# Sample-query broadcast on the tensor engine: split float32r operands in place of one fp32 matmul

A Trainium2 kernel in raw Bass, reviewed for correctness before it was run.

## The reference

~~~python
import jax, jax.numpy as jnp
from jax import lax
import numpy as np
D_MODEL = 1024
BATCH = 1
SEQ = 512
DEPTH = 1
DEC_BATCH = 8
DEC_SEQ = 1
PAST_LEN = 256
PAGE_SIZE = 128
BRANCH_W = 512
CONV_W = BRANCH_W
CONV_K = 3
SB_HEADS = 8
SB_HEAD_DIM = 64
SB_W = SB_HEADS * SB_HEAD_DIM
SB_BIAS_INIT = -6.0
X_HEADS = 4
X_HEAD_DIM = 128
X_W = X_HEADS * X_HEAD_DIM
N_MEM = 256
N_BRANCH = 3
Q_BLOCK = 128
N_GROUPS = 4
EXPERTS_PER_GROUP = 8
N_EXPERTS = N_GROUPS * EXPERTS_PER_GROUP
TOP_K = 2
D_EXPERT = 512
MOE_BLOCK = 128
EPS = 1e-6
SPLIT_SIZES = (CONV_W, CONV_W, CONV_W, SB_W, SB_W, SB_W, X_W, N_BRANCH * D_MODEL)
SPLIT_POINTS = tuple(int(i) for i in np.cumsum(SPLIT_SIZES)[:-1])
D_IN = sum(SPLIT_SIZES)
kernel_name = 'hybrid_conv_stickbreak_memxattn_hmoe_step'
def rms_norm(x, g):
    xf = x.astype(jnp.float32)
    y = xf * lax.rsqrt(jnp.mean(xf * xf, axis=-1, keepdims=True) + EPS)
    return y.astype(x.dtype) * g
def mixer_inputs(x, norm1, w_in, q_norm):
    B, T, _ = x.shape
    u_in, c_gate, b_gate, q, k, v, qx, gate_logits = jnp.split(
        rms_norm(x, norm1) @ w_in, SPLIT_POINTS, axis=-1)
    sb = lambda t: t.reshape(B, T, SB_HEADS, SB_HEAD_DIM)
    qx = rms_norm(qx.reshape(B, T, X_HEADS, X_HEAD_DIM), q_norm)
    return c_gate * u_in, b_gate, sb(q), sb(k), sb(v), qx, gate_logits
def causal_conv(u_ext, w):
    T = u_ext.shape[1] - (CONV_K - 1)
    out = u_ext[:, 0:T] * w[0]
    for j in range(1, CONV_K):
        out = out + u_ext[:, j:j + T] * w[j]
    return out
def stick_breaking(q, k, v, sb_bias, q_pos, k_pos):
    z = jnp.einsum('bqhd,bkhd->bhqk', q, k, preferred_element_type=jnp.float32) * (SB_HEAD_DIM ** -0.5)
    z = z + sb_bias.astype(jnp.float32)[None, :, None, None]
    causal = k_pos[None, :] < q_pos[:, None]
    log_keep = jnp.where(causal, jax.nn.log_sigmoid(-z), 0.0)
    log_a = jax.nn.log_sigmoid(z) + lax.cumsum(log_keep, axis=3, reverse=True) - log_keep
    a = jnp.where(causal, jnp.exp(log_a), 0.0)
    return jnp.einsum('bhqk,bkhd->bqhd', a, v.astype(jnp.float32)).astype(v.dtype)
def stick_breaking_prompt(q, k, v, sb_bias):
    B, S, H, d = q.shape
    nb = S // Q_BLOCK
    qb = q.reshape(B, nb, Q_BLOCK, H, d).swapaxes(0, 1)
    pos = jnp.arange(S)
    out = lax.map(lambda a: stick_breaking(a[0], k, v, sb_bias, a[1], pos),
                  (qb, pos.reshape(nb, Q_BLOCK)))
    return out.swapaxes(0, 1).reshape(B, S, H, d)
def memory_kv(mem, mem_norm, w_mem_kv, k_norm):
    B, M, _ = mem.shape
    mk, mv = jnp.split(rms_norm(mem, mem_norm) @ w_mem_kv, 2, axis=-1)
    mk = rms_norm(mk.reshape(B, M, X_HEADS, X_HEAD_DIM), k_norm)
    return mk, mv.reshape(B, M, X_HEADS, X_HEAD_DIM)
def cross_attend(qx, mk, mv):
    s = jnp.einsum('bthd,bmhd->bhtm', qx, mk, preferred_element_type=jnp.float32) * (X_HEAD_DIM ** -0.5)
    p = jax.nn.softmax(s, axis=-1).astype(mv.dtype)
    return jnp.einsum('bhtm,bmhd->bthd', p, mv)
def grouped_experts(hf, expert, gate, w1, w3, w2):
    T, K = expert.shape
    n = T * K
    e_flat = expert.reshape(-1).astype(jnp.int32)
    tok = jnp.repeat(jnp.arange(T), K)
    order = jnp.argsort(e_flat * n + jnp.arange(n))
    e_sorted = e_flat[order]
    tok_sorted = tok[order]
    counts = jnp.bincount(e_flat, length=N_EXPERTS)
    starts = jnp.cumsum(counts) - counts
    padded = (counts + MOE_BLOCK - 1) // MOE_BLOCK * MOE_BLOCK
    ends = jnp.cumsum(padded)
    dest = (ends - padded)[e_sorted] + jnp.arange(n) - starts[e_sorted]
    n_blocks = -(-(n + N_EXPERTS * (MOE_BLOCK - 1)) // MOE_BLOCK)
    buf = jnp.zeros((n_blocks * MOE_BLOCK, hf.shape[1]), hf.dtype).at[dest].set(hf[tok_sorted])
    block_e = jnp.clip(jnp.searchsorted(ends, jnp.arange(n_blocks) * MOE_BLOCK, side='right'),
                       0, N_EXPERTS - 1)
    def run_block(a):
        xb, e = a
        return (jax.nn.silu(xb @ w1[e]) * (xb @ w3[e])) @ w2[e]
    ybuf = lax.map(run_block, (buf.reshape(n_blocks, MOE_BLOCK, -1), block_e)).reshape(n_blocks * MOE_BLOCK, -1)
    y_sorted = ybuf[dest] * gate.reshape(-1)[order][:, None].astype(hf.dtype)
    return jnp.zeros((T, ybuf.shape[1]), hf.dtype).at[tok_sorted].add(y_sorted)
def hier_moe(h, w_group, b_group, w_router, b_router, w1, w3, w2):
    shp = h.shape
    hf = h.reshape(-1, shp[-1])
    T = hf.shape[0]
    g_logits = (hf @ w_group + b_group).astype(jnp.float32)
    g_prob = jax.nn.softmax(g_logits, axis=-1)
    g_idx = jnp.argmax(g_logits, axis=-1)
    e_logits = (hf @ w_router + b_router).astype(jnp.float32).reshape(T, N_GROUPS, EXPERTS_PER_GROUP)
    e_in = jnp.take_along_axis(e_logits, g_idx[:, None, None], axis=1)[:, 0]
    top_v, top_i = lax.top_k(e_in, TOP_K)
    gate = jax.nn.softmax(top_v, axis=-1) * jnp.take_along_axis(g_prob, g_idx[:, None], axis=1)
    expert = g_idx[:, None] * EXPERTS_PER_GROUP + top_i
    return grouped_experts(hf, expert, gate, w1, w3, w2).reshape(shp)
def merge_and_ffn(x, y_conv, y_sb, y_x, gate_logits, w_branch, w_o, norm2,
                  w_group, b_group, w_router, b_router, w1, w3, w2):
    B, T, _ = x.shape
    ys = jnp.stack([y_conv, y_sb.reshape(B, T, SB_W), y_x.reshape(B, T, X_W)], axis=2)
    branch = jnp.einsum('btgc,gcd->btgd', ys, w_branch)
    gates = jax.nn.sigmoid(gate_logits.reshape(B, T, N_BRANCH, D_MODEL))
    x1 = x + jnp.sum(gates * branch, axis=2) @ w_o
    return x1 + hier_moe(rms_norm(x1, norm2), w_group, b_group, w_router, b_router, w1, w3, w2)
def setup_inputs(seed: int = 0) -> dict:
    key = jax.random.key(seed)
    ks = jax.random.split(key, 32)
    n_pages = PAST_LEN // PAGE_SIZE
    n_phys = (DEC_BATCH * n_pages * 5) // 4
    nrm = lambda k, shape, s: jax.random.normal(k, shape, jnp.float32) * s
    page_table = jax.random.permutation(ks[7], n_phys)[:DEC_BATCH * n_pages].reshape(
        DEC_BATCH, n_pages).astype(jnp.int32)
    return {
        'x_prompt': nrm(ks[0], (BATCH, SEQ, D_MODEL), 1.0),
        'x_sample': nrm(ks[1], (DEC_BATCH, DEC_SEQ, D_MODEL), 1.0),
        'mem_prompt': nrm(ks[2], (BATCH, N_MEM, D_MODEL), 1.0),
        'cache_k': nrm(ks[3], (n_phys, PAGE_SIZE, SB_HEADS, SB_HEAD_DIM), 1.0),
        'cache_v': nrm(ks[4], (n_phys, PAGE_SIZE, SB_HEADS, SB_HEAD_DIM), 1.0),
        'cache_mem_k': nrm(ks[5], (DEC_BATCH, N_MEM, X_HEADS, X_HEAD_DIM), 1.0),
        'cache_mem_v': nrm(ks[6], (DEC_BATCH, N_MEM, X_HEADS, X_HEAD_DIM), 1.0),
        'state_conv': nrm(ks[8], (DEC_BATCH, CONV_K - 1, CONV_W), 1.0),
        'page_table': page_table,
        'norm1': 1.0 + nrm(ks[9], (D_MODEL,), 0.02),
        'w_in': nrm(ks[10], (D_MODEL, D_IN), D_MODEL ** -0.5),
        'conv_w': nrm(ks[11], (CONV_K, CONV_W), CONV_K ** -0.5),
        'sb_bias': SB_BIAS_INIT + nrm(ks[26], (SB_HEADS,), 0.1),
        'mem_norm': 1.0 + nrm(ks[12], (D_MODEL,), 0.02),
        'w_mem_kv': nrm(ks[13], (D_MODEL, 2 * X_W), D_MODEL ** -0.5),
        'q_norm': 1.0 + nrm(ks[14], (X_HEAD_DIM,), 0.02),
        'k_norm': 1.0 + nrm(ks[15], (X_HEAD_DIM,), 0.02),
        'w_branch': nrm(ks[16], (N_BRANCH, BRANCH_W, D_MODEL), BRANCH_W ** -0.5),
        'w_o': nrm(ks[17], (D_MODEL, D_MODEL), D_MODEL ** -0.5),
        'norm2': 1.0 + nrm(ks[18], (D_MODEL,), 0.02),
        'w_group': nrm(ks[19], (D_MODEL, N_GROUPS), D_MODEL ** -0.5),
        'b_group': nrm(ks[20], (N_GROUPS,), 0.01),
        'w_router': nrm(ks[21], (D_MODEL, N_EXPERTS), D_MODEL ** -0.5),
        'b_router': nrm(ks[22], (N_EXPERTS,), 0.01),
        'w1': nrm(ks[23], (N_EXPERTS, D_MODEL, D_EXPERT), D_MODEL ** -0.5),
        'w3': nrm(ks[24], (N_EXPERTS, D_MODEL, D_EXPERT), D_MODEL ** -0.5),
        'w2': nrm(ks[25], (N_EXPERTS, D_EXPERT, D_MODEL), D_EXPERT ** -0.5),
    }
def reference(x_prompt, x_sample, mem_prompt, cache_k, cache_v, cache_mem_k, cache_mem_v,
              state_conv, page_table, norm1, w_in, conv_w, sb_bias, mem_norm, w_mem_kv, q_norm, k_norm,
              w_branch, w_o, norm2, w_group, b_group, w_router, b_router, w1, w3, w2):
    moe = (w_group, b_group, w_router, b_router, w1, w3, w2)
    u_p, bg_p, q_p, k_p, v_p, qx_p, gl_p = mixer_inputs(x_prompt, norm1, w_in, q_norm)
    y_conv_p = bg_p * causal_conv(jnp.pad(u_p, ((0, 0), (CONV_K - 1, 0), (0, 0))), conv_w)
    conv_prompt = u_p[:, -(CONV_K - 1):]
    y_sb_p = stick_breaking_prompt(q_p, k_p, v_p, sb_bias)
    mem_k_p, mem_v_p = memory_kv(mem_prompt, mem_norm, w_mem_kv, k_norm)
    y_x_p = cross_attend(qx_p, mem_k_p, mem_v_p)
    y_prompt = merge_and_ffn(x_prompt, y_conv_p, y_sb_p, y_x_p, gl_p, w_branch, w_o, norm2, *moe)
    n_batch, dec_seq = x_sample.shape[0], x_sample.shape[1]
    past = page_table.shape[1] * PAGE_SIZE
    u_s, bg_s, q_s, k_s, v_s, qx_s, gl_s = mixer_inputs(x_sample, norm1, w_in, q_norm)
    u_ext = jnp.concatenate([state_conv.astype(u_s.dtype), u_s], axis=1)
    y_conv_s = bg_s * causal_conv(u_ext, conv_w)
    conv_sample = u_ext[:, -(CONV_K - 1):]
    k_all = jnp.concatenate([cache_k[page_table].reshape(n_batch, past, SB_HEADS, SB_HEAD_DIM), k_s], axis=1)
    v_all = jnp.concatenate([cache_v[page_table].reshape(n_batch, past, SB_HEADS, SB_HEAD_DIM), v_s], axis=1)
    y_sb_s = stick_breaking(q_s, k_all, v_all, sb_bias, past + jnp.arange(dec_seq), jnp.arange(past + dec_seq))
    y_x_s = cross_attend(qx_s, cache_mem_k, cache_mem_v)
    y_sample = merge_and_ffn(x_sample, y_conv_s, y_sb_s, y_x_s, gl_s, w_branch, w_o, norm2, *moe)
    return (y_prompt, y_sample, k_p, v_p, conv_prompt, mem_k_p, mem_v_p, k_s, v_s, conv_sample)
_drawn_inputs = setup_inputs
def setup_inputs(seed=0):
    import zlib
    import numpy as np
    out = dict(_drawn_inputs(seed))
    spreads = {}
    factors = {'sb_bias': 6.983,
     'mem_norm': 2.895,
     'q_norm': 8.0,
     'k_norm': 2.808,
     'b_group': 17.731,
     'b_router': 7.229}
    for name, (base, spread) in spreads.items():
        noise = np.random.default_rng([zlib.crc32(name.encode()), seed]).standard_normal(out[name].shape)
        drawn = base * np.exp(spread * noise) if base else spread * noise
        out[name] = __import__('jax').numpy.asarray(drawn.astype(out[name].dtype))
    for name, factor in factors.items():
        out[name] = (out[name] * factor).astype(out[name].dtype)
    return out
~~~

## The kernel before

This version passed the check below.

Parts that the change does not touch are left out, as marked.

~~~python
from contextlib import ExitStack
import concourse.bass as bass
from concourse import mybir
F32 = mybir.dt.float32
F32R = mybir.dt.float32r
I32 = mybir.dt.int32
ALU = mybir.AluOpType
ACT = mybir.ActivationFunctionType
AX = mybir.AxisListType
P = 128
D = 1024
SEQ = 512
NB = 8
TOK = SEQ + NB
NT = SEQ // P + 1
HALF_TOK = TOK // 2
KD = D // P
W = 512
CW = W // P
HEADS, HD = 8, 64
XH, XD = 4, 128
NM = 256
PAST = 256
PAGES = PAST // P
CONV_K = 3
NG, EPG = 4, 8
NE = NG * EPG
NR = NG + NE
DE = 512
EPS = 1e-6
SB_SCALE = HD ** -0.5
X_SCALE = XD ** -0.5
CHUNKS = 6656 // P
IN_CHUNKS = 28
RING = 4
U0, C0, B0, X0, V0, K0, Q0 = (CW * i for i in range(7))
PART1, FIRST = 4 * CW, 3 * CW
BRANCH_ORDER = (0, 2, 1)
YS_AT = (U0, B0, C0)
KEY_RING = 3
COLS = 32
WS, OUTS_KEPT = 3, 4
PER = P // COLS
CAP = 64
EXTRA = (2 * TOK) // CAP
BLOCKS = NE + EXTRA
SLOTS = BLOCKS * CAP
SCORE_AT = (0, 512, 1024, 896)
SCORE_N = 1280
SUM_AT = (1536, 2048, 1280, 2432)
def build(nc, io):
    ctx = ExitStack()
    with ctx:
        start = -(-nc.sbuf_base // 64) * 64
        at = {}
        for name, size in (("x", 20480), ("xn", 33280), ("ws", 32768), ("ys", 24960), ("qk", 33280),
                           ("t", 61824), ("misc", 6144)):
            at[name] = start
            start += size
        def place(name, region, offset, shape, dt=F32):
            return nc.alloc_sbuf_tensor_at(name, [P] + list(shape), dt, offset=at[region] + offset)
        used = [0]
        def misc(name, shape, dt=F32):
            n = 1
            for s in shape:
                n *= s
            t = place(name, "misc", used[0], shape, dt)
            used[0] += -(-4 * n // 32) * 32
            assert used[0] <= 6144, used
            return t
        def sem(name):
            return ctx.enter_context(nc.semaphore(name))
        ident = misc("ident", [P])
        tri_from = misc("tri_from", [P])
        tri_before = misc("tri_before", [P])
        ones = misc("ones", [P])
        norm1_t = misc("norm1_t", [KD])
        mnorm_t = misc("mnorm_t", [KD])
        qnorm_t = misc("qnorm_t", [1])
        conv_t = misc("conv_t", [CONV_K, CW])
        sbias_bc = misc("sbias_bc", [HEADS])
        knorm_bc = misc("knorm_bc", [XD])
        rbias_bc = misc("rbias_bc", [NR])
        ss = misc("ss", [NT])
        rs = misc("rs", [NT])
        ss_mem = misc("ss_mem", [2])
        rs_mem = misc("rs_mem", [2])
        ss_mk = misc("ss_mk", [2 * XH])
        rs_mk = misc("rs_mk", [2 * XH])
        ss_qx = misc("ss_qx", [NT * XH])
        rs_qx = misc("rs_qx", [NT * XH])
        page_i = misc("page_i", [NB * PAGES], I32)
        page_f = misc("page_f", [NB * PAGES])
        row_f = misc("row_f", [1])
        page_row = misc("page_row", [NB * PAGES], I32)
        xst_tmp = misc("xst_tmp", [KD, NB])
        state_t = misc("state_t", [2, CW, NB])
        xmax = misc("xmax", [2, 2])
        xneg = misc("xneg", [2, 2])
        xsum = misc("xsum", [2, 2])
        xrec = misc("xrec", [2, 2])
        pm_max = misc("pm_max", [1])
        pm_neg = misc("pm_neg", [1])
        pm_sum = misc("pm_sum", [1])
        pm_rec = misc("pm_rec", [1])
        ss2 = misc("ss2", [NT])
        rs2 = misc("rs2", [NT])
        x_in = place("x_in", "x", 0, [NT, D])
        q_s = place("q_s", "x", 0, [W])
        qx_s = place("qx_s", "x", 2048, [W])
        v_s = place("v_s", "x", 4096, [W])
        k_s = place("k_s", "x", 6144, [W])
        conv_out = place("conv_out", "x", 8192, [W])
        state = place("state", "x", 10240, [2 * W])
        zs = place("zs", "x", 14336, [2, NB, HEADS])
        z_abs = place("z_abs", "x", 14848, [2, NB, HEADS])
        z_sp = place("z_sp", "x", 15360, [2, NB, HEADS])
        z_raw = place("z_raw", "x", 15872, [2, NB, HEADS])
        zm = place("zm", "x", 16384, [2, NB, XH])
        pm = place("pm", "x", 16640, [NM])
        pm_t = place("pm_t", "x", 17664, [2, NB, COLS])
        y_four = [place("y_four0", "x", 12288, [W]), place("y_four1", "x", 2048, [W])]
        vals = place("vals", "x", 4096, [2, PAGES, W])
        x1 = place("x1", "x", 0, [NT, D])
        xn_hi = place("xn_hi", "xn", 0, [KD, TOK], F32R)
        xn_lo = place("xn_lo", "xn", 16640, [KD, TOK], F32R)
        w_raw = place("w_raw", "ws", 0, [RING, KD, P])
        w_lo = place("w_lo", "ws", 0, [RING, KD, P], F32R)
        w_hi = place("w_hi", "ws", 16384, [RING, KD, P], F32R)
        proj = place("proj", "ys", 0, [IN_CHUNKS, TOK])
        w_o = place("w_o_sb", "qk", 0, [KD, D])
        v_tok = place("v_tok", "t", 0, [NT - 1, W])
        mem_t = place("mem_t", "t", 8192, [KD, NM])
        mem_in = place("mem_in", "t", 16384, [2, D])
        junk = place("junk", "t", 24576, [D])
        w_mem = place("w_mem", "t", 29056, [KD, D])
        keys = place("keys", "t", 8192, [KEY_RING, PAGES, W])
        k_out = place("k_out", "t", 16384, [2, W])
        mk = place("mk", "t", 20480, [2, W])
        dot = place("dot", "t", 20480, [2, W])
        mv = place("mv", "t", 24576, [2, W])
        mk_t = place("mk_t", "t", 28672, [XH, NM])
        mk_sq = place("mk_sq", "t", 36992, [2, W])
        a_s = place("a_s", "t", 28672, [2, NB, COLS])
        z_sb = place("z_sb", "t", 8192, [2, SCORE_N])
        y_lo = place("y_lo", "ys", 0, [3 * CW, TOK], F32R)
        w_br_lo = place("w_br_lo", "t", 53632, [RING, CW, P], F32R)
        sp_sb = place("sp_sb", "t", 18432, [2, SCORE_N])
        gate_sb = place("gate_sb", "t", 32768, [2, TOK])
        merged = place("merged", "t", 36992, [KD, TOK])
        w_br = place("w_br", "t", 53632, [RING, CW, P])
        chunk = 4 * TOK
        y_hi_conv = [place(f"y_hi_conv{c}", region, at_chunk * chunk, [TOK], F32R) for c, (region, at_chunk) in enumerate(
            (("ys", C0 + 2), ("ys", C0 + 3), ("qk", V0 - FIRST + 2), ("qk", V0 - FIRST + 3)))]
        y_hi_x = place("y_hi_x", "ys", U0 * chunk, [CW, TOK], F32R)
        y_hi_sb = place("y_hi_sb", "ys", B0 * chunk, [CW, TOK], F32R)
        y_hi = (y_hi_conv, [y_hi_x[:, c, :] for c in range(CW)], [y_hi_sb[:, c, :] for c in range(CW)])
        w_br_hi = [place("w_br_hi_conv", "ys", (B0 + 3) * chunk, [CW, P], F32R),
                   place("w_br_hi_x", "t", 30720, [CW, P], F32R), place("w_br_hi_sb", "ys", U0 * chunk, [CW, P], F32R)]
        qx_sq = place("qx_sq", "ys", U0 * chunk, [XH, TOK])
        prob = place("prob", "ys", C0 * chunk, [2, 2, NM])
        prob_t = place("prob_t", "qk", (V0 - FIRST) * chunk, [2, SEQ])
        a_sb = place("a_sb", "qk", 0, [2, SCORE_N])
        w1_sb = [place("w1_a", "t", 0, [KD, DE]), place("w1_b", "ws", 16384, [KD, DE]), place("w1_c", "xn", 0, [KD, DE])]
        w3_sb = [place("w3_a", "t", 16384, [KD, DE]), place("w3_b", "qk", 0, [KD, DE]), place("w3_c", "ys", 0, [KD, DE])]
        w2_sb = [place("w2_a", "ws", 0, [CW, D]), place("w2_b", "qk", 16384, [CW, D]), place("w2_c", "xn", 16640, [CW, D])]
        h_tok = place("h_tok", "ys", 0, [NT, D])
        norm2_bc = place("norm2_bc", "ys", 20480, [D])
        h_t = place("h_t", "xn", 0, [KD, TOK])
        xg = [place(f"xg_{j}", "t", 44160 + 4096 * j, [D]) for j in range(WS)]
        xg_t = place("xg_t", "t", 56448, [2, KD, CAP])
# ... lines 172 to 204 left out
        rev = route("rev", [EPG])
        limits = route("limits", [TOK // CAP])
        over_part = route("over_part", [NE, TOK // CAP])
        pick1 = route("pick1", [NT, NG, EPG])
        pick2 = route("pick2", [NT, NG, EPG])
# ... lines 210 to 239 left out
        h_dram = nc.dram_tensor("h_dram", [TOK, D], F32, kind="Internal").ap()
        y_dram = nc.dram_tensor("y_dram", [SLOTS, D], F32, kind="Internal").ap()
        acc_all = ctx.enter_context(nc.psum_tensor("acc_all", [P, 8 * 512], F32))
# ... lines 243 to 258 left out
        MS_MEM, MS_QX, MS_MK, MS_H = NT + 1, NT + 2, NT + 3, NT + 4
# ... lines 260 to 281 left out
        GATES, MID_STORES = 3 * KD, 16 * (11 + EXTRA * CAP // SEQ)
        POOL_CONSTS = 3 + 9 + 2
# ... lines 284 to 298 left out
        START_TILES = (NT - 1, 0, 1, 2, 3)
        def cols(b, first, n):
            return acc_all[:, b * 512 + first:b * 512 + first + n]
        MERGE_TILES = (0, NT - 1, 1, 2, 3)
        ZM_AT, PMT_AT, SUMS_AT = 0, 256, 0
# ... lines 304 to 311 left out
        def _(sp):
# ... lines 313 to 347 left out
            def store_keys(tt):
                sp.wait_ge(tp_sb, JOB_K + tt + 1)
                if tt < NT - 1:
                    sp.dma_start(io["k_p"][tok(tt), :], k_out[:, tt % 2, :]).then_inc(kout_st[tt % 2], 16)
                else:
                    sp.dma_start(io["k_s"], k_s[0:NB, :]).then_inc(mid_st, 16)
            for m in range(PART1, IN_CHUNKS):
# ... lines 355 to 361 left out
                if m == 20:
                    sp.wait_ge(tp_sb, JOB_V + NT)
                    for tt in range(NT - 1):
                        sp.dma_start(io["v_p"][tok(tt), :], v_tok[:, tt, :]).then_inc(mid_st, 16)
                    sp.dma_start(io["v_s"], v_s[0:NB, :]).then_inc(mid_st, 16)
                if m == 24:
                    sp.wait_ge(tp_sb, JOB_MP + 4)
                    sp.dma_start(io["mem_v"].rearrange("(t p) c -> p t c", p=P), mv[:, :, :]).then_inc(mid_st, 16)
                    for n in range(RING):
                        load_branch(n)
                if m == 25:
                    sp.wait_ge(mk_ok, 1)
                    sp.dma_start(io["mem_k"].rearrange("(t p) c -> p t c", p=P), mk[:, :, :]).then_inc(mid_st, 16)
                    sp.dma_start(io["conv_s"][:, 0, :], state[0:NB, W:2 * W]).then_inc(mid_st, 16)
            sp.wait_ge(tp_sb, JOB_U + 1)
            sp.dma_start(io["conv_p"], conv_out[0:2, :]).then_inc(mid_st, 16)
            sp.dma_start(io["conv_s"][:, 1, :], conv_out[2:2 + NB, :]).then_inc(mid_st, 16)
# ... lines 379 to 446 left out
        def _(pool):
            steps_done = [0]
            def link(ins):
                steps_done[0] += 1
                ins.then_inc(pool_step, 1)
                pool.wait_ge(pool_step, steps_done[0])
            pool.memset(ident[:, :], 0.0).then_inc(pool_step, 1)
            pool.memset(tri_from[:, :], 1.0).then_inc(pool_step, 1)
            pool.memset(tri_before[:, :], 1.0).then_inc(pool_step, 1)
# ... lines 456 to 465 left out
            pool.iota(row_f[:, :], pattern=[[0, 1]], base=0, channel_multiplier=1,
                      allow_small_or_imprecise_dtypes=True).then_inc(consts, 1)
            pool.wait_ge(rows_ok, 1)
            def load_key(n):
# ... lines 470 to 479 left out
            def load_val(b):
                slot = b % 2
                pool.wait_ge(val_used, NB + b - 1)
                for j in range(PAGES):
# ... lines 484 to 486 left out
                    ).then_inc(val_ld[slot], 16)
            pool.wait_ge(tp_sb, JOB_MP + 4)
            load_key(0)
            load_key(1)
# ... lines 491 to 508 left out
            pool.iota(tok_f[:, :], pattern=[[P, NT]], base=0, channel_multiplier=1,
                      allow_small_or_imprecise_dtypes=True).then_inc(pool_step, 1)
            pool.iota(steps[:, :], pattern=[[1, EXTRA]], base=0, channel_multiplier=0,
                      allow_small_or_imprecise_dtypes=True).then_inc(pool_step, 1)
            pool.iota(first_slot[:, :], pattern=[[CAP, NE]], base=0, channel_multiplier=0,
                      allow_small_or_imprecise_dtypes=True).then_inc(pool_step, 1)
            pool.iota(rev[:, :], pattern=[[-1, EPG]], base=EPG, channel_multiplier=0,
                      allow_small_or_imprecise_dtypes=True).then_inc(pool_step, 1)
            pool.iota(limits[:, :], pattern=[[CAP, TOK // CAP]], base=CAP, channel_multiplier=0,
                      allow_small_or_imprecise_dtypes=True).then_inc(pool_step, 1)
            pool.iota(block_at[:, :], pattern=[[CAP, BLOCKS + 1]], base=0, channel_multiplier=0,
                      allow_small_or_imprecise_dtypes=True).then_inc(pool_step, 1)
            pool.iota(pos_at[:, :], pattern=[[1, CAP]], base=-CAP, channel_multiplier=0,
                      allow_small_or_imprecise_dtypes=True).then_inc(pool_step, 1)
            pool.memset(low_tri[:, :, :], 1.0).then_inc(pool_step, 1)
            pool.memset(valid[:, :], 1.0).then_inc(pool_step, 1)
# ... lines 525 to 564 left out
        def _(pe):
# ... lines 566 to 610 left out
            def job_bank(n):
                if n >= 4:
                    pe.wait_ge(tp_sb, n - 3)
                return bank(4 + n % 4)
            def turn_tokens(n, first, tt):
# ... lines 616 to 633 left out
            for m in range(PART1, IN_CHUNKS):
                project(m, m % RING)
                if m == 16:
                    pe.wait_ge(qxsq_ok, 1)
                    out = job_bank(JOB_QSS)
                    for tt in range(NT):
                        for h in range(XH):
                            mm = pe.matmul(out[0:rows(tt), tt * XH + h:tt * XH + h + 1], qx_sq[:, h, tok(tt)],
                                           ones[:, 0:1], start=True, stop=True)
                    mm.then_inc(tp_ps, 1)
                    pe.wait_ge(xn_ok, NT + 2)
# ... lines 645 to 655 left out
                elif m in (20, 21, 22, 23):
                    pe.wait_ge(proj_ld, 32)
                    if m == 20:
                        pe.wait_ge(tp_sb, JOB_MT + 4)
                    project_memory(m - 20)
                elif m == 24:
                    turn_tokens(JOB_Q, Q0, NT - 1)
                    pe.wait_ge(qxn_ok, 1)
                    turn_tokens(JOB_QX, X0, NT - 1)
                elif m == 25:
                    for tt in range(3):
# ... lines 667 to 670 left out
                elif m == 27:
                    pe.wait_ge(u_ok, CW)
                    out = job_bank(JOB_U)
                    for c in range(CW):
                        mm = turn(out[0:2 + NB, c * P:(c + 1) * P], proj[:, C0 + c, SEQ - 2:TOK], P)
                    mm.then_inc(tp_ps, 1)
                    pe.wait_ge(mk_ok, 1)
# ... lines 678 to 680 left out
                            for mt in range(2):
                                mm = turn(out[:, hh * NM + mt * P:hh * NM + (mt + 1) * P],
                                          mk[:, mt, (2 * q + hh) * XD:(2 * q + hh + 1) * XD], P)
                        mm.then_inc(tp_ps, 1)
            def branch(slot, group, out):
                first = YS_AT[group]
                for c in range(CW):
                    hi, lo = y_hi[group][c], y_lo[:, first + c, :]
                    for w, x, begin, end in ((w_br_hi[group][:, c, :], hi, c == 0, False),
                                             (w_br_hi[group][:, c, :], lo, False, False),
                                             (w_br_lo[:, slot, c, :], hi, False, c == CW - 1)):
                        for a in range(2):
                            mm = pe.matmul(out[:, a, :], w, x[:, a * HALF_TOK:(a + 1) * HALF_TOK], start=begin, stop=end)
                return mm
            def broadcast_query(n):
                if n >= 1:
                    pe.wait_ge(bq_used, n)
                b = n % NB
                q = qx_s if n < NB else q_s
                pe.matmul(bank(4), ident[0:NB, b:b + 1].to_broadcast([NB, P]), q[0:NB, :], start=True,
                          stop=True).then_inc(bq_ps, 1)
            def cross_scores(u):
                h, part = divmod(u, 2)
                if u >= 1:
                    pe.wait_ge(cs_exp, 2 * u)
                out = bank(6).rearrange("p (t m) -> p t m", t=2)
                for t in range(2):
                    mm = pe.matmul(out[:, t, :], proj[:, X0 + h, tok(2 * part + t)], mk_t[:, h, :], start=True, stop=True)
                mm.then_inc(cs_ps, 1)
            def turn_probs(u):
                h, part = divmod(u, 2)
                pe.wait_ge(cs_nrm, u + 1)
                if u >= 1:
                    pe.wait_ge(ct_sb, u)
                if h >= 1:
                    pe.wait_ge(cy_sb, h)
                for mt in range(2):
                    for t in range(2):
                        mm = turn(bank(7)[:, (2 * mt + t) * P:(2 * mt + t + 1) * P], prob[:, u % 2, t, mt * P:(mt + 1) * P], P)
# ... lines 720 to 725 left out
            def two_values(kind, b, weight):
                for slot in range(2):
                    pe.wait_ge((mval_ld if kind == 0 else val_ld)[slot], (16 if kind == 0 else 32) * (b // 2 + 1))
                for j in range(2):
                    for s in (b, b + 1):
# ... lines 731 to 739 left out
            def point(p):
# ... lines 741 to 757 left out
                if 11 <= p < 15:
# ... lines 759 to 761 left out
                    two_values(0, 2 * (p - 11), pm_t)
            pe.wait_ge(tp_sb, JOBS)
            for n in range(KD):
                pe.wait_ge(split_lo, IN_CHUNKS + n + 1)
# ... lines 766 to 828 left out
            for h in range(HEADS):
# ... lines 830 to 854 left out
                if h == 0:
# ... lines 856 to 861 left out
                    pe.matmul(cols(5, SUMS_AT + per, per), tri_from[:, :], z_sp[:, 1, :, :], start=True, stop=True,
                              skip_group_check=True).then_inc(ss_ps, 1)
            values(HEADS // 2 - 1)
            pe.wait_ge(z_read, HEADS)
# ... lines 866 to 997 left out
        def _(act):
# ... lines 999 to 1033 left out
            act.wait_ge(xst_f, 1)
            act.activation(xn_hi[:, :, SEQ:TOK], xst_tmp[:, :, :], ACT.Copy).then_inc(xt_hi, 1)
            split_chunk(1)
            act.wait_ge(norm_ld, 16)
# ... lines 1038 to 1218 left out
            act.activation(logits_t[0:NR, 0:SEQ], bank(6)[0:NR, :], ACT.Copy).then_inc(lgt_sb, 1)
            act.activation(logits_t[0:NR, SEQ:TOK], bank(7)[0:NR, 0:NB], ACT.Copy).then_inc(lgt_sb, 1)
            act.wait_ge(lg_max, 1)
            act.activation(g_exp[:, :, :], g_tmp[:, :, :], ACT.Exp).then_inc(lg_exp, 1)
# ... lines 1223 to 1246 left out
        def _(dve):
# ... lines 1248 to 1266 left out
            def rest(slot, m):
                dve.wait_ge(split_hi, m + 1)
                dve.tensor_tensor(w_lo[:, slot, :, :], w_raw[:, slot, :, :], w_hi[:, slot, :, :].bitcast(F32),
                                  ALU.subtract).then_inc(split_lo, 1)
            def rest_chunk(m):
                rest(m % RING, m)
            dve.wait_ge(norm_ld, 16)
            dve.wait_ge(xst_ps, 1)
            dve.tensor_tensor(xst_tmp[:, :, :], cols(2, 384, KD * NB).rearrange("p (k b) -> p k b", k=KD),
                              norm1_t[:, :].unsqueeze(2).to_broadcast([P, KD, NB]), ALU.mult).then_inc(xst_f, 1)
            rest_chunk(0)
            dve.wait_ge(xt_hi, 1)
            dve.tensor_tensor(xn_lo[:, :, SEQ:TOK], xst_tmp[:, :, :], xn_hi[:, :, SEQ:TOK].bitcast(F32),
                              ALU.subtract).then_inc(xt_lo, 1)
            rest_chunk(1)
            for k in range(KD):
                dve.wait_ge(xt_hi, k + 2)
                dve.scalar_tensor_tensor(out=xn_lo[:, k, 0:SEQ], in0=bank(4 + k % 4), scalar=norm1_t[:, k:k + 1],
                                         in1=xn_hi[:, k, 0:SEQ].bitcast(F32), op0=ALU.mult, op1=ALU.subtract).then_inc(xt_lo, 1)
            rest_chunk(2)
            rest_chunk(3)
            dve.wait_ge(sumsq_ok, NT + 2)
            dve.tensor_scalar(ss_mem[:, :], ss_mem[:, :], 1.0 / D, EPS, ALU.mult, ALU.add).then_inc(ms_ok, 1)
            rest_chunk(4)
            dve.wait_ge(sqrt_ok, MS_MEM)
            link(dve.reciprocal(rs_mem[:, :], rs_mem[:, :]))
            rest_chunk(5)
            dve.wait_ge(page_ld, 16)
            dve.wait_ge(consts, 5)
            link(dve.tensor_copy(page_f[:, :], page_i[:, :]))
            link(dve.tensor_reduce(tile_sum[:, :], ident[:, :].rearrange("p (s x) -> p x s", s=PER)[:, COLS - NB:, :],
                                   AX.X, ALU.add))
            link(dve.tensor_scalar(page_f[:, :], page_f[:, :], float(P), row_f[:, 0:1], ALU.mult, ALU.add))
            dve.tensor_copy(page_row[:, :], page_f[:, :]).then_inc(rows_ok, 1)
            with dve.Fori(1, PART1 // RING) as i:
                for j in range(RING):
                    rest((j + 2) % RING, RING * i + j + 2)
            for t in range(2):
                dve.tensor_scalar(mem_in[:, t, :], mem_in[:, t, :], rs_mem[:, t:t + 1], None, ALU.mult).then_inc(xn_ok, 1)
            def take(n, out, src):
                dve.wait_ge(tp_ps, n + 1)
                dve.tensor_copy(out, src).then_inc(tp_sb, 1)
            def job_out(n):
                return bank(4 + n % 4)
            full = (NT - 1) * XH
            heads = mk[:, :, :].rearrange("p t (h d) -> p (t h) d", d=XD)
            dve.wait_ge(xt_ps, KD)
            dve.memset(ss_qx[:, :], 1.0).then_inc(dve_step, 1)
            dve.memset(pm_t[:, :, :, :], 0.0).then_inc(dve_step, 1)
            steps_done[0] += 2
            dve.wait_ge(small_ld, 16 * 6)
            for m in range(PART1, IN_CHUNKS):
                rest_chunk(m + 2)
                if m == 16:
# ... lines 1321 to 1324 left out
                    dve.tensor_scalar(ss_qx[0:NB, full:full + XH], out[0:NB, full:full + XH], 1.0 / XD, EPS, ALU.mult,
                                      ALU.add).then_inc(tp_sb, 1)
                    dve.wait_ge(tp_sb, JOB_QSS + 1)
                    dve.sem_inc(ms_ok, 1)
                elif m in (17, 18):
                    for q in (2 * (m - 17), 2 * (m - 17) + 1):
                        n = JOB_MT + q
                        dve.wait_ge(tp_ps, n + 1)
                        dve.tensor_tensor(mem_t[:, 2 * q:2 * q + 2, :], job_out(n).rearrange("p (k m) -> p k m", k=2),
                                          mnorm_t[:, 2 * q:2 * q + 2].unsqueeze(2).to_broadcast([P, 2, NM]), ALU.mult
                                          ).then_inc(tp_sb, 1)
                elif m == 19:
                    for tt in range(NT):
                        n = JOB_V + tt
                        take(n, v_tok[:, tt, :] if tt < NT - 1 else v_s[0:NB, :], job_out(n)[0:rows(tt), :])
                    dve.wait_ge(sqrt_ok, MS_QX)
                    link(dve.reciprocal(rs_qx[:, :], rs_qx[:, :]))
                    link(dve.tensor_scalar(rs_qx[:, :], rs_qx[:, :], X_SCALE, None, ALU.mult))
                    take(JOB_STATE, state_t[:, :, :, :],
                         job_out(JOB_STATE)[:, 0:2 * CW * NB].rearrange("p (j c b) -> p j c b", j=2, c=CW))
                    dve.wait_ge(tp_sb, JOB_STATE + 1)
                elif m in (20, 21, 22, 23):
                    mt, half = divmod(m - 20, 2)
                    n = JOB_MP + m - 20
                    take(n, (mk, mv)[half][:, mt, :], job_out(n))
                    if m == 20:
                        dve.wait_ge(qxsq_ok, 1)
                        dve.tensor_scalar(proj[:, X0:X0 + XH, :], proj[:, X0:X0 + XH, :], qnorm_t[:, 0:1], None,
                                          ALU.mult).then_inc(qxn_ok, 1)
                    if m == 23:
                        dve.wait_ge(tp_sb, n + 1)
                        link(dve.tensor_tensor(mk_sq[:, :, :], mk[:, :, :], mk[:, :, :], ALU.mult))
                        link(dve.tensor_reduce(ss_mk[:, :], mk_sq[:, :, :].rearrange("p t (h d) -> p (t h) d", d=XD),
                                               AX.X, ALU.add))
                        dve.tensor_scalar(ss_mk[:, :], ss_mk[:, :], 1.0 / XD, EPS, ALU.mult, ALU.add).then_inc(ms_ok, 1)
                elif m == 24:
                    take(JOB_Q, q_s[0:NB, :], job_out(JOB_Q)[0:NB, :])
                    dve.wait_ge(tp_ps, JOB_QX + 1)
                    dve.tensor_tensor(qx_s[0:NB, :].rearrange("p (h d) -> p h d", h=XH),
                                      job_out(JOB_QX)[0:NB, :].rearrange("p (h d) -> p h d", h=XH),
                                      rs_qx[0:NB, full:full + XH].unsqueeze(2).to_broadcast([NB, XH, XD]), ALU.mult
                                      ).then_inc(tp_sb, 1)
                elif m == 25:
                    dve.wait_ge(sqrt_ok, MS_MK)
                    link(dve.reciprocal(rs_mk[:, :], rs_mk[:, :]))
                    link(dve.tensor_tensor(heads, heads, rs_mk[:, :].unsqueeze(2).to_broadcast([P, 2 * XH, XD]), ALU.mult))
                    dve.tensor_tensor(heads, heads, knorm_bc[:, :].unsqueeze(1).to_broadcast([P, 2 * XH, XD]),
                                      ALU.mult).then_inc(mk_ok, 1)
                if m in (25, 26):
                    for tt in (range(3) if m == 25 else range(3, NT)):
                        n = JOB_K + tt
                        if 2 <= tt < NT - 1:
                            dve.wait_ge(kout_st[tt % 2], 16)
                        take(n, k_out[:, tt % 2, :] if tt < NT - 1 else k_s[0:NB, :], job_out(n)[0:rows(tt), :])
                if 21 <= m < 21 + CW:
                    c = m - 21
                    dve.wait_ge(pj_sb, PART1 + C0 + c + 3)
                    dve.tensor_tensor(proj[:, C0 + c, :], proj[:, C0 + c, :], proj[:, U0 + c, :], ALU.mult).then_inc(u_ok, 1)
                    dve.wait_ge(u_ok, c + 1)
                    link(dve.tensor_scalar(proj[:, c, :], proj[:, C0 + c, :], conv_t[:, 2, c:c + 1], None, ALU.mult))
                    for back in (1, 2):
                        tap = conv_t[:, 2 - back, c:c + 1]
                        dve.scalar_tensor_tensor(out=proj[:, c, back:SEQ], in0=proj[:, C0 + c, 0:SEQ - back], scalar=tap,
                                                 in1=proj[:, c, back:SEQ], op0=ALU.mult, op1=ALU.add)
                        link(dve.scalar_tensor_tensor(out=proj[:, c, SEQ:TOK], in0=state_t[:, 2 - back, c, :],
                                                      scalar=tap, in1=proj[:, c, SEQ:TOK], op0=ALU.mult, op1=ALU.add))
                if m == 27:
                    take(JOB_U, conv_out[0:2 + NB, :], job_out(JOB_U)[0:2 + NB, :])
# ... lines 1393 to 1397 left out
            def merge(n, place, part):
# ... lines 1399 to 1401 left out
                if n < KD:
                    dve.tensor_tensor(total, gate, part, ALU.mult).then_inc(mg_ok, 1)
                else:
                    dve.tensor_tensor(gate, gate, part, ALU.mult).then_inc(term_ok, 1)
                    dve.wait_ge(term_ok, n - KD + 1)
                    dve.tensor_tensor(total, total, gate, ALU.add).then_inc(mg_ok, 1)
            def dots(n):
                b = n % NB
                heads_n, dim = (XH, XD) if n < NB else (HEADS, HD)
                dve.wait_ge(bq_ps, n + 1)
                dve.wait_ge(key_ld[n % KEY_RING], 32 * (n // KEY_RING + 1))
                if n >= 1:
                    dve.wait_ge(dot_ok, n)
                else:
                    dve.wait_ge(mid_st, MID_STORES)
                dve.tensor_tensor(dot[:, :, :], keys[:, n % KEY_RING, :, :],
                                  bank(4).unsqueeze(1).to_broadcast([P, 2, W]), ALU.mult).then_inc(bq_used, 1)
                dve.wait_ge(bq_used, n + 1)
                out = zm[:, :, b, :] if n < NB else z_raw[:, :, b, :]
                dve.tensor_reduce(out, dot[:, :, :].rearrange("p j (h d) -> p j h d", d=dim), AX.X, ALU.add).then_inc(dot_ok, 1)
            def two_out(kind, b):
# ... lines 1423 to 1427 left out
            def rest_branch(n, slot, group):
                dve.wait_ge(wb_hi, n + 1)
                dve.tensor_tensor(w_br_lo[:, slot, :, :], w_br[:, slot, :, :], w_br_hi[group][:, :, :].bitcast(F32),
                                  ALU.subtract).then_inc(wb_lo, 1)
            def rest_inputs(group, hi):
                dve.wait_ge(xt_hi, KD + 2 + group)
                first = YS_AT[group]
                if group == 0:
                    for c in range(CW):
                        last = dve.tensor_tensor(y_lo[:, first + c, :], proj[:, first + c, :], hi[c][:, :].bitcast(F32),
                                                 ALU.subtract)
                else:
                    last = dve.tensor_tensor(y_lo[:, first:first + CW, :], proj[:, first:first + CW, :],
                                             hi[:, :, :].bitcast(F32), ALU.subtract)
                last.then_inc(xt_lo, 1)
            m32 = NB * XH
            rest_inputs(0, y_hi_conv)
            for n in range(KD):
# ... lines 1446 to 1448 left out
                dve.wait_ge(cs_ps, u + 1)
                if u >= 2:
                    dve.wait_ge(cs_exp, 2 * (u - 1))
                link(dve.tensor_reduce(xmax[:, u % 2, :], bank(6).rearrange("p (t m) -> p t m", t=2), AX.X, ALU.max))
                col = 2 * part * XH + h
                dve.scalar_tensor_tensor(out=xneg[:, u % 2, :], in0=xmax[:, u % 2, :], scalar=-1.0,
                                         in1=rs_qx[:, col:col + XH + 1:XH], op0=ALU.mult, op1=ALU.mult).then_inc(cs_mx, 1)
                dots(2 * n)
                if n == 4:
                    dve.wait_ge(zm_ps, 1)
                    link(dve.tensor_reduce(pm_max[0:m32, :], cols(5, ZM_AT, NM)[0:m32], AX.X, ALU.max))
                    dve.tensor_scalar(pm_neg[0:m32, :], pm_max[0:m32, :], -1.0, None, ALU.mult).then_inc(zm_mx, 1)
                if n == 5:
                    dve.wait_ge(pmt_ps, 1)
                    dve.tensor_copy(pm_t[:, :, :, 0:XH].rearrange("p t b h -> p (t b) h"),
                                    cols(5, PMT_AT, 2 * m32).rearrange("p (t h) -> p t h", h=XH)).then_inc(pmt_sb, 1)
                if n >= 6:
                    two_out(0, 2 + 4 * (n - 6))
                merge(n, merged[:, n, :], acc_pair(2))
                dots(2 * n + 1)
                dve.wait_ge(cs_exp, 2 * (u + 1))
                link(dve.reciprocal(xrec[:, u % 2, :], xsum[:, u % 2, :]))
                dve.tensor_tensor(prob[:, u % 2, :, :], prob[:, u % 2, :, :],
                                  xrec[:, u % 2, :].unsqueeze(2).to_broadcast([P, 2, NM]), ALU.mult).then_inc(cs_nrm, 1)
                if n == 4:
                    dve.wait_ge(pm_exp, 1)
                    link(dve.reciprocal(pm_rec[0:m32, :], pm_sum[0:m32, :]))
                    dve.tensor_scalar(pm[0:m32, :], pm[0:m32, :], pm_rec[0:m32, :], None, ALU.mult).then_inc(pm_ok, 1)
                if n in (5, 6):
                    two_out(0, 4 * (n - 5))
            for g in range(2):
                dve.wait_ge(yt_ps, g + 1)
                turned = bank(5 - g).rearrange("p (c s x) -> p c s x", c=CW, s=PER)
                for c in range(XH):
                    last = dve.tensor_copy(proj[:, B0 + c, SEQ + PER * g:SEQ + PER * (g + 1)], turned[:, c, :, c])
                last.then_inc(yt_sb, 1)
            dve.wait_ge(cs_ps, 2 * XH)
# ... lines 1486 to 1492 left out
            dve.scalar_tensor_tensor(out=zs[:, :, :, :].rearrange(flat), in0=z_raw[:, :, :, :].rearrange(flat),
                                     scalar=SB_SCALE, in1=sbias_bc[:, :].unsqueeze(1).to_broadcast([P, 2 * NB, HEADS]),
                                     op0=ALU.mult, op1=ALU.add).then_inc(zs_ok, 1)
            softplus(0)
# ... lines 1497 to 1499 left out
            for h in range(HEADS):
# ... lines 1501 to 1507 left out
                dve.tensor_tensor(z_sb[:, h % 2, 0:cut_at], z_sb[:, h % 2, 0:cut_at],
                                  acc_all[:, SUM_AT[0]:SUM_AT[0] + cut_at], ALU.subtract)
                dve.tensor_tensor(z_sb[:, h % 2, cut_at:SCORE_N], z_sb[:, h % 2, cut_at:SCORE_N],
                                  acc_all[:, low:low + SCORE_N - cut_at], ALU.subtract).then_inc(t_ok, 1)
                if 2 <= h < 6:
                    two_out(1, 2 * (h - 2))
# ... lines 1514 to 1526 left out
                if h == 0:
# ... lines 1528 to 1530 left out
                    dve.tensor_tensor(zs_flat, zs_flat, cols(5, SUMS_AT, 2 * per).rearrange("p (j n) -> p j n", j=2),
                                      ALU.subtract).then_inc(ts_ok, 1)
            rest_inputs(2, y_hi_sb)
            with dve.Fori(0, KD // RING) as i:
# ... lines 1535 to 1574 left out
            dve.tensor_tensor(g_tmp[:, :, :], logits[:, :, 0:NG], bc(g_top[:, :].unsqueeze(2), [P, NT, NG]),
                              ALU.subtract).then_inc(lg_max, 1)
            def first_best(one, values, best, tmp, n):
                link(dve.tensor_tensor(tmp, values, bc(best.unsqueeze(2), [P, NT, n]), ALU.is_equal))
# ... lines 1579 to 1678 left out
INS = {
# ... lines 1680 to 1684 left out
OUTS = (
# ... lines 1686 to 1689 left out
FLAT = {
# ... lines 1691 to 1694 left out
def kernel(**inputs):
# ... lines 1696 to 1698 left out
    U_IN, C_IN, B_IN, Q_IN, K_IN, V_IN, X_IN, GATE_IN = (CW * i for i in range(8))
# ... lines 1700 to 1716 left out
    for name in INS:
        v = np.ascontiguousarray(a[name])
        arrays["in_" + name] = v
        io[name] = nc.dram_tensor("in_" + name, v.shape, mybir.dt.from_np(v.dtype), kind="ExternalInput").ap()
    for name, shape in OUTS:
        io[name] = nc.dram_tensor("out_" + name, shape, F32, kind="ExternalOutput").ap().rearrange(FLAT[name])
# ... lines 1723 to 1726 left out
~~~

## The change

Each decode query row is spread over all 128 partitions by a matmul against a broadcast identity column, 16 times in all. The change replaces the single fp32 matmul with two float32r passes. Each query is split into a rounded high part and a residual, and both passes accumulate into the same PSUM bank, so precision is kept at a lower PE cost. The residuals overwrite the query rows in place. The high parts borrow two chunks of `merged` that are filled late, with one extra wait before the last chunk is written.

~~~diff
--- before.py
+++ after.py
@@ -70,8 +70,9 @@
             return t
         def sem(name):
             return ctx.enter_context(nc.semaphore(name))
         ident = misc("ident", [P])
+        ident_r = misc("ident_r", [NB], F32R)
         tri_from = misc("tri_from", [P])
         tri_before = misc("tri_before", [P])
         ones = misc("ones", [P])
         norm1_t = misc("norm1_t", [KD])
@@ -107,8 +108,10 @@
         rs2 = misc("rs2", [NT])
         x_in = place("x_in", "x", 0, [NT, D])
         q_s = place("q_s", "x", 0, [W])
         qx_s = place("qx_s", "x", 2048, [W])
+        q_lo = place("q_lo", "x", 0, [W], F32R)
+        qx_lo = place("qx_lo", "x", 2048, [W], F32R)
         v_s = place("v_s", "x", 4096, [W])
         k_s = place("k_s", "x", 6144, [W])
         conv_out = place("conv_out", "x", 8192, [W])
         state = place("state", "x", 10240, [2 * W])
@@ -147,8 +150,10 @@
         w_br_lo = place("w_br_lo", "t", 53632, [RING, CW, P], F32R)
         sp_sb = place("sp_sb", "t", 18432, [2, SCORE_N])
         gate_sb = place("gate_sb", "t", 32768, [2, TOK])
         merged = place("merged", "t", 36992, [KD, TOK])
+        qx_hi = place("qx_hi", "t", 36992 + 4 * 4 * TOK, [W], F32R)
+        q_hi = place("q_hi", "t", 36992 + 7 * 4 * TOK, [W], F32R)
         w_br = place("w_br", "t", 53632, [RING, CW, P])
         chunk = 4 * TOK
         y_hi_conv = [place(f"y_hi_conv{c}", region, at_chunk * chunk, [TOK], F32R) for c, (region, at_chunk) in enumerate(
             (("ys", C0 + 2), ("ys", C0 + 3), ("qk", V0 - FIRST + 2), ("qk", V0 - FIRST + 3)))]
@@ -695,11 +700,12 @@
             def broadcast_query(n):
                 if n >= 1:
                     pe.wait_ge(bq_used, n)
                 b = n % NB
-                q = qx_s if n < NB else q_s
-                pe.matmul(bank(4), ident[0:NB, b:b + 1].to_broadcast([NB, P]), q[0:NB, :], start=True,
-                          stop=True).then_inc(bq_ps, 1)
+                hi, lo = (qx_hi, qx_lo) if n < NB else (q_hi, q_lo)
+                row = ident_r[0:NB, b:b + 1].to_broadcast([NB, P])
+                pe.matmul(bank(4), row, hi[0:NB, :], start=True, stop=False)
+                pe.matmul(bank(4), row, lo[0:NB, :], start=False, stop=True).then_inc(bq_ps, 1)
             def cross_scores(u):
                 h, part = divmod(u, 2)
                 if u >= 1:
                     pe.wait_ge(cs_exp, 2 * u)
@@ -1295,8 +1301,9 @@
             dve.wait_ge(consts, 5)
             link(dve.tensor_copy(page_f[:, :], page_i[:, :]))
             link(dve.tensor_reduce(tile_sum[:, :], ident[:, :].rearrange("p (s x) -> p x s", s=PER)[:, COLS - NB:, :],
                                    AX.X, ALU.add))
+            link(dve.tensor_copy(ident_r[:, :], ident[:, 0:NB]))
             link(dve.tensor_scalar(page_f[:, :], page_f[:, :], float(P), row_f[:, 0:1], ALU.mult, ALU.add))
             dve.tensor_copy(page_row[:, :], page_f[:, :]).then_inc(rows_ok, 1)
             with dve.Fori(1, PART1 // RING) as i:
                 for j in range(RING):
@@ -1363,8 +1370,13 @@
                     dve.tensor_tensor(qx_s[0:NB, :].rearrange("p (h d) -> p h d", h=XH),
                                       job_out(JOB_QX)[0:NB, :].rearrange("p (h d) -> p h d", h=XH),
                                       rs_qx[0:NB, full:full + XH].unsqueeze(2).to_broadcast([NB, XH, XD]), ALU.mult
                                       ).then_inc(tp_sb, 1)
+                    dve.wait_ge(tp_sb, JOB_QX + 1)
+                    dve.tensor_copy(q_hi[0:NB, :], q_s[0:NB, :])
+                    link(dve.tensor_copy(qx_hi[0:NB, :], qx_s[0:NB, :]))
+                    dve.tensor_tensor(q_lo[0:NB, :], q_s[0:NB, :], q_hi[0:NB, :].bitcast(F32), ALU.subtract)
+                    link(dve.tensor_tensor(qx_lo[0:NB, :], qx_s[0:NB, :], qx_hi[0:NB, :].bitcast(F32), ALU.subtract))
                 elif m == 25:
                     dve.wait_ge(sqrt_ok, MS_MK)
                     link(dve.reciprocal(rs_mk[:, :], rs_mk[:, :]))
                     link(dve.tensor_tensor(heads, heads, rs_mk[:, :].unsqueeze(2).to_broadcast([P, 2 * XH, XD]), ALU.mult))
@@ -1463,8 +1475,10 @@
                     dve.tensor_copy(pm_t[:, :, :, 0:XH].rearrange("p t b h -> p (t b) h"),
                                     cols(5, PMT_AT, 2 * m32).rearrange("p (t h) -> p t h", h=XH)).then_inc(pmt_sb, 1)
                 if n >= 6:
                     two_out(0, 2 + 4 * (n - 6))
+                if n == KD - 1:
+                    dve.wait_ge(bq_ps, 2 * NB)
                 merge(n, merged[:, n, :], acc_pair(2))
                 dots(2 * n + 1)
                 dve.wait_ge(cs_exp, 2 * (u + 1))
                 link(dve.reciprocal(xrec[:, u % 2, :], xsum[:, u % 2, :]))
~~~

## The check

The check is the build for the chip, then a run in the instruction-level simulator with its race detector on. The run must end, and the outputs must be finite and agree with the reference within bounds. The ways it can end:

A. it passes
B. a data race: two accesses to the same memory (SBUF, PSUM or DRAM) that nothing orders, a PSUM bank conflict among them
C. a semaphore race: a wait that different increments can meet, or an increment or clear that is not ordered with a wait and can change what the wait sees
D. deadlock or hang: instructions wait on each other for ever, whether the build finds the cycle, the simulator stops, or the run times out
E. NaN or inf turns up in an output or on the way
F. wrong values: finite, but they differ from the reference by more than the check allows
G. a read of memory that was never written or still holds another tile's data, or an access out of bounds
H. the build refuses the kernel: no space, an operand or instruction that the hardware rules do not allow, or a check of the builder such as low-precision accumulation
I. the chip stops the program with an error

## The review, before the run

**Placement of the high parts (greatest risk).** A `merged` chunk is 4*520 = 2080 bytes.
- `qx_hi` occupies t+45312..47360, inside chunk 4. `q_hi` occupies t+51552..53600, inside chunk 7, and `w_br` starts at 53632.
- `mk_sq` ends at 41088 and `gate_sb` at 36928, so neither overlaps.
- `w_mem` (29056..61824) does overlap. Its last reader is `project_memory(3)`. DVE takes `JOB_MP + 3` at m == 23 after a `tp_ps` wait, before it writes the high parts at m == 24. Safe.

**Reuse by the merge.**
- `qx_hi` is read by queries 0..7. `merge(4, ...)` follows `dots(8)`, which waited for `bq_ps` >= 9. Safe.
- `q_hi` is read by queries 8..15. Before `merge(7)`, `dots(14)` proves only 15 queries. The new `dve.wait_ge(bq_ps, 2 * NB)` covers query 15.

**Can that wait hang?**
- `broadcast_query(15)` needs `bq_used` >= 15, which `dots(14)` supplies before the wait.
- `two_out(0, 6)` also precedes the wait.
- `turn_probs(7)` needs `cs_nrm` 8, which follows `dots(15)`. It must therefore already sit after query 15 on PE in the version that passed.
- A hang would need PE to wait for `merge(7)` before issuing query 15. The body of `point` is not shown, but its numbering (p = 11..14 paired with `two_out` after `dots(p)`) gives no reason for that.

**Writes on DVE.**
- `dve.wait_ge(tp_sb, JOB_QX + 1)` orders the `q_s` and `qx_s` writes before the copies.
- The `q_hi` copy carries no increment, but the linked `qx_hi` copy follows it on the same engine. The convolution code relies on the same pattern: an unlinked `scalar_tensor_tensor`, then a linked one.
- The residual subtractions are paired the same way.
- `q_lo` over `q_s` is an exact in-place elementwise write, as with `w_lo` over `w_raw`.

**Visibility to PE.** The old `tp_sb` increments come before the residual writes. PE waits for `tp_sb` >= `JOBS`, however, and the later increments (`JOB_K`, `JOB_U`) come after DVE has waited on the linked residual. `ident_r` is written much earlier, after `consts` >= 5, and is also covered.

**Other users of the bytes.** `y_four1` shares x+2048 with `qx_lo`. It replaces the same `qx_s` lifetime, and queries 0..7 are finished by then. Every operand reads rows 0:NB only, and those rows are written.

**PSUM bank 4.** The pair is adjacent on PE: `start=True, stop=False`, then `start=False, stop=True` over the same 512 columns. By the Trainium skill's PSUM page the first clears the written bits of the bank and the second adds. `bq_ps` still rises once per query, on the second matmul. `bq_used` still protects the bank from the next query.

**Counts.** `link` numbers its own waits, so the three added links shift them consistently. `bq_ps` reaches 16, equal to the new wait.

**Space.** The visible `misc` tensors add up to about 4.4 KB of 6144 with the 32 bytes of `ident_r`. Hidden lines may add some, but the margin is wide.

**Dtypes.** Both matmul operands are F32R, and each was written as F32R by DVE. The stationary operand is a step-0 broadcast with K = 8. The fp32 version already used that shape, but no visible F32R matmul has a broadcast stationary. A builder rule on float32r patterns is the main route to a refusal. The column counts, 128 and 512, are even and fit one bank.

**Numerics.** The weight is exactly 1.0, so the result is high plus rounded residual, close to full fp32. This holds if DVE's `tensor_copy` rounds on an F32R output, as its F32R subtractions do elsewhere.

**Least trust:** the broadcast F32R row `ident_r[0:NB, b:b + 1].to_broadcast([NB, P])`, then the `q_hi` alias with its wait.

A 0.77, B 0.04, C 0.02, D 0.04, E 0.01, F 0.04, G 0.01, H 0.06, I 0.01

Forecast: A.

## The result

The version passed the check.

## Which parts matter

Each of these was run through the same check:

- the change without its part at lines 699 to 701 (from `q = qx_s if n < NB else q_s`) of the kernel before: read memory that it had not written, or went out of bounds ("RuntimeError: Attempt to read data for sbuf tensor qx_s_87 (id: 44) accessed memory that's potentially conflicting with /   - qx_lo_89 (line 61, ")
- the change without its part at lines 1367 to 1467 (from `elif m == 25:`) of the kernel before: read memory that it had not written, or went out of bounds ("RuntimeError: Attempt to read data for sbuf tensor qx_hi_131 (id: 88) accessed memory that's potentially conflicting with /   - w_mem_116 (line 61, ")

## Why

**High parts inside `merged`.** A chunk of `merged` is 4*520 = 2080 bytes, so `qx_hi` lies in chunk 4 and `q_hi` in chunk 7. Trip n of the branch loop runs `dots(2 * n)`, then `merge(n, merged[:, n, :], acc_pair(2))`, then `dots(2 * n + 1)`. `dots(n)` begins with `dve.wait_ge(bq_ps, n + 1)`.

Queries 0 to 7 read `qx_hi`. Before `merge(4, ...)`, `dots(8)` has waited for `bq_ps` >= 9, so all eight are done. By the printed waits, chunk 3 would have been too early: `dots(6)` shows only seven queries finished.

Queries 8 to 15 read `q_hi`. Even in the last chunk, `dots(14)` shows only 15 of 16. The added `dve.wait_ge(bq_ps, 2 * NB)` under `if n == KD - 1:` covers the last one. The `bq_used` handshake does not block it, because `broadcast_query(15)` needs `bq_used` >= 15 and `dots(14)` posts that before the wait. The order of PE's calls in `point` is not printed; that the run ended shows the wait was met.

**Taking over the bytes of `w_mem`.** `w_mem` spans t+29056 to t+61824 and contains both high parts. At m == 23 DVE takes the last memory projection after `dve.wait_ge(tp_ps, n + 1)`, and it writes the high parts at m == 24. The run without the DVE part was refused because a read of `qx_hi` was "potentially conflicting with" `w_mem`. The new writes are what make those bytes belong to `qx_hi`.

**Residuals written over the queries.** `q_lo` shares its bytes with `q_s`, and `qx_lo` with `qx_s`. `dve.wait_ge(tp_sb, JOB_QX + 1)` lets the queries land. The copies to the high parts then finish, through `link`, before the subtractions overwrite the queries. Each subtraction reads and writes the same element positions.

The old names are stale from then on, so PE must change along with DVE. The run without the PE part shows this: the read of `qx_s` was refused because `qx_lo` had taken its place.

**Visibility to PE.** DVE waits on the linked `qx_lo` subtraction before it goes on to the K and U jobs, which raise `tp_sb` later. PE passes `pe.wait_ge(tp_sb, JOBS)` before the branch loop that starts the queries. `ident_r` is written far earlier, in a linked copy after `dve.wait_ge(consts, 5)`.

**PSUM bank 4 and counts.** The two matmuls are adjacent and cover the same 512 columns, the first with `start=True, stop=False` and the second with `start=False, stop=True`. Only the second raises `bq_ps`, so a query still counts once and 16 queries meet 2 * NB = 16. An increment on both matmuls would have made every `bq_ps` wait pass too early; that was not run.

**Numerics.** The weight is 1.0, so the sum is the rounded high part plus the residual, itself stored as float32r. The outputs stayed within bounds.

**Not settled.** The second omitted part spans both the split and the added wait, so no run isolates the wait. Lines of `merge` and `point` that are left out might already order query 15 before `merge(7)`. By the printed lines the wait is needed. The `ident_r` copy and its F32R dtype were not taken out either.

## On a chip

The pass does not show that a chip rounds float32r copies and matmul operands as the simulator does, nor that the two passes save time; nothing shown settles either. The two-pass accumulation itself rests on the Trainium skill's page "PSUM — Partial Sum Buffer": the first matmul clears the written bits of its bank and the second adds to it.

## The review in hindsight

The forecast was right. The main step was the count against the merge order: "Before `merge(7)`, `dots(14)` proves only 15 queries", closed by the new wait, together with `merge(4, ...)` against `dots(8)`. The review also showed that `bq_used` does not block the wait, by placing its post in `dots(14)` ahead of it, and said that the rest depended on the unprinted body of `point`.

It named the overlap of the high parts with `w_mem` and ordered it through the m == 23 take; the run without the DVE part reported exactly that pair of tensors. Its largest doubt outside a pass, a builder rule against a broadcast F32R stationary operand, did not come true. The printed lines could not have settled that doubt, and holding it at 0.06 was fair.

## What to carry to other kernels

When a matmul operand is split into a high part and a residual that overwrites its source, every reader that runs after the overwrite must move to the new tensors in the same change; the run that kept the old reader was refused. When the new tensors borrow bytes from a buffer filled later, count for each piece how many reads the existing waits prove finished before that piece is written, and add a wait where the count is short, checking that the wait can be met. When one matmul becomes two that accumulate into the same columns, start the bank on the first only and raise the semaphore on the last only.
